# A change to a kernel

A Trainium2 kernel in Tile. Each change is traced through the code before it is run; then its result is given, and at the end why.

## The inputs

From the reference program:

~~~python
D_MODEL = 1024
BATCH = 1
SEQ = 1024
DEPTH = 2
N_META = 16
NORM_EPS = 1e-6
SSM_D_INNER = 2 * D_MODEL
SSM_HEAD_DIM = 64
SSM_HEADS = SSM_D_INNER // SSM_HEAD_DIM
SSM_GROUPS = 4
SSM_HEADS_PER_GROUP = SSM_HEADS // SSM_GROUPS
SSM_STATE = 128
SSM_CONV = 4
SSM_CHUNK = 256
SSM_CONV_DIM = SSM_D_INNER + 2 * SSM_GROUPS * SSM_STATE
SSM_IN_DIM = SSM_D_INNER + SSM_CONV_DIM + SSM_HEADS
SB_HEAD_DIM = 64
SB_HEADS = D_MODEL // SB_HEAD_DIM
SB_WIDTH = SB_HEADS * SB_HEAD_DIM
SB_Q_BLOCK = 128
D_FF = 256 * ((8 * D_MODEL // 3 + 255) // 256)
FFN_CONV = 3
kernel_name = 'hybrid_ssd_stickbreaking_yoco'
_drawn_inputs = setup_inputs
def setup_inputs(seed: int = 0) -> dict:
    key = jax.random.key(seed)
    ks = jax.random.split(key, 32)
    n_a = DEPTH // 2
    n_b = DEPTH - n_a
    f32 = jnp.float32
    def nrm(k, shape, scale):
        return jax.random.normal(k, shape, f32) * scale
    def gain(k, shape):
        return 1.0 + 0.02 * jax.random.normal(k, shape, f32)
    dt0 = jnp.exp(jax.random.uniform(ks[6], (n_a, SSM_HEADS), f32, np.log(1e-3), np.log(1e-1)))
    dt_bias = dt0 + jnp.log(-jnp.expm1(-dt0))
    return {
        'x': jax.random.normal(ks[0], (BATCH, SEQ, D_MODEL), f32),
        'meta_tokens': nrm(ks[1], (N_META, D_MODEL), 1.0),
        'ssd_norm': gain(ks[2], (n_a, D_MODEL)),
        'ssd_w_in': nrm(ks[3], (n_a, D_MODEL, SSM_IN_DIM), D_MODEL ** -0.5),
        'ssd_conv_w': nrm(ks[4], (n_a, SSM_CONV, SSM_CONV_DIM), SSM_CONV ** -0.5),
        'ssd_conv_b': nrm(ks[5], (n_a, SSM_CONV_DIM), 0.02),
        'ssd_dt_bias': dt_bias,
        'ssd_a_log': jnp.log(jax.random.uniform(ks[7], (n_a, SSM_HEADS), f32, 1.0, 16.0)),
        'ssd_d_skip': jax.random.uniform(ks[8], (n_a, SSM_HEADS), f32, 0.5, 1.5),
        'ssd_gate_norm': gain(ks[9], (n_a, SSM_D_INNER)),
        'ssd_w_out': nrm(ks[10], (n_a, SSM_D_INNER, D_MODEL), SSM_D_INNER ** -0.5),
        'kv_norm': gain(ks[11], (D_MODEL,)),
        'w_kv': nrm(ks[12], (D_MODEL, 2 * SB_WIDTH), D_MODEL ** -0.5),
        'sb_norm': gain(ks[13], (n_b, D_MODEL)),
        'sb_w_q': nrm(ks[14], (n_b, D_MODEL, SB_WIDTH), D_MODEL ** -0.5),
        'sb_w_o': nrm(ks[15], (n_b, SB_WIDTH, D_MODEL), SB_WIDTH ** -0.5),
        'ffn_norm': gain(ks[16], (DEPTH, D_MODEL)),
        'ffn_w_up': nrm(ks[17], (DEPTH, D_MODEL, 2 * D_FF), D_MODEL ** -0.5),
        'ffn_conv_w': nrm(ks[18], (DEPTH, FFN_CONV, 2 * D_FF), FFN_CONV ** -0.5),
        'ffn_conv_b': nrm(ks[19], (DEPTH, 2 * D_FF), 0.02),
        'ffn_w_down': nrm(ks[20], (DEPTH, D_FF, D_MODEL), D_FF ** -0.5),
        'final_norm': gain(ks[21], (D_MODEL,)),
    }
def setup_inputs(seed=0):
    import zlib
    import numpy as np
    out = dict(_drawn_inputs(seed))
    spreads = {}
    factors = {'ssd_gate_norm': 3.409,
     'kv_norm': 6.223,
     'sb_norm': 8.0,
     'ffn_norm': 3.678,
     'ffn_conv_b': 3.706,
     'final_norm': 2.754}
    for name, (base, spread) in spreads.items():
        noise = np.random.default_rng([zlib.crc32(name.encode()), seed]).standard_normal(out[name].shape)
        drawn = base * np.exp(spread * noise) if base else spread * noise
        out[name] = jnp.asarray(drawn.astype(out[name].dtype))
    for name, factor in factors.items():
        out[name] = (out[name] * factor).astype(out[name].dtype)
    return out
~~~

## The kernel

This version passes the check below.

~~~python
from contextlib import ExitStack
import concourse.bass as bass
import concourse.tile as tile
from concourse import mybir
from concourse._compat import with_exitstack
F32 = mybir.dt.float32
F32R = mybir.dt.float32r
AF = mybir.ActivationFunctionType
ALU = mybir.AluOpType
P = 128
D = 1024
KD = D // P
META = 16
SEQ = 1024
L = META + SEQ
EPS = 1e-6
CB = 116
CH = [(c * CB, min(CB, L - c * CB)) for c in range(9)]
TT = [(0, 348), (348, 348), (696, 344)]
TW = 352
HALO = 4
GROUPS = 4
GH = 8
HEADS = GROUPS * GH
DI = 2048
ST = 128
FF = 2816
KF = FF // P
PAIRS = 8
SCALE = 0.125
NEG = -1.0e30
_PAR = {}
_n = 0
for _name, _w in (
    ("ssd_norm", KD), ("ffn_norm0", KD), ("ffn_norm1", KD), ("kv_norm", KD), ("sb_norm", KD), ("final_norm", KD),
    ("gate_norm", 16), ("ssd_conv_b", 24), ("ssd_conv_w", 24 * 4),
    ("ffn_conv_b0", 44), ("ffn_conv_b1", 44), ("ffn_conv_w0", 44 * 3), ("ffn_conv_w1", 44 * 3),
):
    _PAR[_name] = (_n, _w)
    _n += _w
NPAR = _n
class Trunk:
    def __init__(self, ctx, tc, a):
        self.tc, self.nc, self.a = tc, tc.nc, a
        nc = self.nc
        self.cp = ctx.enter_context(tc.tile_pool(name="cp", bufs=1))
        self.tp = ctx.enter_context(tc.tile_pool(name="tp", bufs=84))
        self.up = ctx.enter_context(tc.tile_pool(name="up", bufs=8))
        self.wp = ctx.enter_context(tc.tile_pool(name="wp", bufs=3))
        self.mp = ctx.enter_context(tc.tile_pool(name="mp", bufs=4, space=bass.MemoryType.PSUM))
        self.sp = ctx.enter_context(tc.tile_pool(name="sp", bufs=4, space=bass.MemoryType.PSUM))
        self.dp = ctx.enter_context(tc.tile_pool(name="dp", bufs=1, space=bass.MemoryType.DRAM))
        self.n = 0
        self.consts()
    def nm(self, s):
        self.n += 1
        return f"{s}_{self.n}"
    def T(self, s, dt=F32):
        return self.tp.tile([P, TW], dt, tag="T", name=self.nm(s))
    def tmp(self, s):
        return self.up.tile([P, TW], F32, tag="U", name=self.nm(s))
    def mm(self, s="mm"):
        return self.mp.tile([P, 512], F32, tag="mm", name=self.nm(s))
    def sm(self, s="sm"):
        return self.sp.tile([P, 512], F32, tag="sm", name=self.nm(s))
    def par(self, name, i=0, w=1):
        o, _ = _PAR[name]
        return self.params[:, o + i : o + i + w]
    def consts(self):
        nc, cp = self.nc, self.cp
        self.params = cp.tile([P, NPAR], F32, tag="params", name="params")
        nc.gpsimd.dma_start(self.params, self.a["params"])
        self.ident = cp.tile([P, P], F32, tag="ident", name="ident")
        nc.gpsimd.memset(self.ident, 0.0)
        nc.gpsimd.affine_select(out=self.ident, in_=self.ident, compare_op=ALU.not_equal, fill=1.0, base=0,
                                pattern=[[-1, P]], channel_multiplier=1)
        self.mean_d = cp.tile([P, P], F32, tag="mean_d", name="mean_d")
        nc.vector.memset(self.mean_d, 1.0 / D)
        self.mean_g = cp.tile([P, P], F32, tag="mean_g", name="mean_g")
        nc.vector.memset(self.mean_g, GROUPS / DI)
        self.one = cp.tile([P, 1], F32, tag="one", name="one")
        nc.vector.memset(self.one, 1.0)
        self.zero = cp.tile([P, HALO], F32, tag="zero", name="zero")
        nc.vector.memset(self.zero, 0.0)
        self.dmask = cp.tile([P, CB], F32, tag="dmask", name="dmask")
        nc.gpsimd.memset(self.dmask, 0.0)
        nc.gpsimd.affine_select(out=self.dmask, in_=self.dmask, compare_op=ALU.is_ge, fill=NEG, base=0,
                                pattern=[[1, CB]], channel_multiplier=-1)
        self.seen = cp.tile([P, CB], F32, tag="seen", name="seen")
        nc.gpsimd.memset(self.seen, 1.0)
        nc.gpsimd.affine_select(out=self.seen, in_=self.seen, compare_op=ALU.is_gt, fill=0.0, base=0,
                                pattern=[[-1, CB]], channel_multiplier=1)
        self.unseen = cp.tile([P, CB], F32, tag="unseen", name="unseen")
        nc.gpsimd.memset(self.unseen, 0.0)
        nc.gpsimd.affine_select(out=self.unseen, in_=self.unseen, compare_op=ALU.is_gt, fill=1.0, base=0,
                                pattern=[[-1, CB]], channel_multiplier=1)
    def load_w(self, src, n, gain=None, pool=None, tags=("wh", "wl"), bufs=None):
        nc = self.nc
        pool = pool or self.wp
        w32 = self.wp.tile([P, 1024], F32, tag="w32", name=self.nm("w32"))
        nc.sync.dma_start(w32[:, :n], src)
        if gain is not None:
            v = w32[:, :n].rearrange("p (k c) -> p k c", k=KD)
            g = gain.unsqueeze(2).to_broadcast([P, KD, n // KD])
            nc.gpsimd.tensor_tensor(v, v, g, op=ALU.mult)
        wh = pool.tile([P, 1024], F32R, tag=tags[0], name=self.nm("wh"))
        wl = pool.tile([P, 1024], F32R, tag=tags[1], name=self.nm("wl"))
        nc.scalar.activation(wh[:, :n], w32[:, :n], AF.Copy)
        nc.vector.tensor_tensor(wl[:, :n], w32[:, :n], wh[:, :n].bitcast(F32), op=ALU.subtract)
        return wh, wl
    def mm3(self, out, wh, wl, uh, ul, first, last):
        mm = self.nc.tensor.matmul
        mm(out, wh, uh, start=first, stop=False)
        mm(out, wh, ul, start=False, stop=False)
        mm(out, wl, uh, start=False, stop=last)
    def split(self, t, n, s):
        nc = self.nc
        hi, lo = self.T(s + "h", F32R), self.T(s + "l", F32R)
        nc.scalar.activation(hi[:, :n], t[:, :n], AF.Copy)
        nc.vector.tensor_tensor(lo[:, :n], t[:, :n], hi[:, :n].bitcast(F32), op=ALU.subtract)
        return hi, lo
    def rstd(self, acc, n, mean):
        nc = self.nc
        ps = self.sm("ms")
        nc.tensor.matmul(ps[:, :n], mean, acc[:, :n], start=True, stop=True)
        y, b = self.tmp("y"), acc
        nc.scalar.activation(y[:, :n], ps[:, :n], AF.Ln)
        nc.scalar.activation(y[:, :n], y[:, :n], AF.Exp, scale=-0.5)
        nc.vector.tensor_tensor(b[:, :n], y[:, :n], y[:, :n], op=ALU.mult)
        nc.vector.tensor_tensor(b[:, :n], b[:, :n], ps[:, :n], op=ALU.mult)
        nc.vector.tensor_scalar(b[:, :n], b[:, :n], -0.5, 1.5, op0=ALU.mult, op1=ALU.add)
        nc.vector.tensor_tensor(y[:, :n], y[:, :n], b[:, :n], op=ALU.mult)
        return y
    def square_sum(self, tiles, n, width):
        nc = self.nc
        acc = None
        for i, t in enumerate(tiles):
            q = self.tmp("sq")
            nc.scalar.activation(q[:, :n], t[:, :n], AF.Square)
            if i == 0:
                acc = q
            elif i == 1:
                nc.vector.scalar_tensor_tensor(acc[:, :n], acc[:, :n], EPS * width / P, q[:, :n], op0=ALU.add, op1=ALU.add)
            else:
                nc.vector.tensor_tensor(acc[:, :n], acc[:, :n], q[:, :n], op=ALU.add)
        return acc
    def norm(self, h, j, gain, prev, halo=True):
        nc = self.nc
        n = TT[j][1]
        r = self.rstd(self.square_sum([h[k][j] for k in range(KD)], n, D), n, self.mean_d)
        out = []
        for k in range(KD):
            u = self.tmp("u")
            if gain is None:
                nc.vector.tensor_tensor(u[:, :n], h[k][j][:, :n], r[:, :n], op=ALU.mult)
            else:
                nc.vector.scalar_tensor_tensor(u[:, :n], h[k][j][:, :n], self.par(gain, k), r[:, :n], op0=ALU.mult, op1=ALU.mult)
            hi, lo = self.T("uh", F32R), self.T("ul", F32R)
            if halo:
                for t, i in ((hi, 0), (lo, 1)):
                    src = self.zero if j == 0 else prev[k][i][:, TT[j - 1][1] : TT[j - 1][1] + HALO].bitcast(F32)
                    nc.scalar.activation(t[:, :HALO], src, AF.Copy)
            nc.scalar.activation(hi[:, HALO : HALO + n], u[:, :n], AF.Copy)
            nc.vector.tensor_tensor(lo[:, HALO : HALO + n], u[:, :n], hi[:, HALO : HALO + n].bitcast(F32), op=ALU.subtract)
            out.append((hi, lo))
        return out
    def project(self, w, u, j, halo, m=P, kb=KD):
        n = TT[j][1]
        ps = self.mm()
        o, e = HALO - halo, HALO + n
        for k in range(kb):
            hi, lo = u[j][k]
            self.mm3(ps[:m, : halo + n], w[0][:, k * m : k * m + m], w[1][:, k * m : k * m + m], hi[:, o:e], lo[:, o:e], k == 0, k == kb - 1)
        return ps
    def conv(self, ps, out, n, taps, halo, wcol, bcol):
        nc = self.nc
        o = halo - taps + 1
        nc.scalar.activation(out, ps[:, o : o + n], AF.Identity, scale=wcol(0), bias=bcol)
        for i in range(1, taps):
            nc.vector.scalar_tensor_tensor(out, ps[:, o + i : o + i + n], wcol(i), out, op0=ALU.mult, op1=ALU.add)
    def load_x(self, pool):
        nc, a = self.nc, self.a
        h = [[None] * 3 for _ in range(KD)]
        for j in range(3):
            xs = []
            for c in range(3 * j, 3 * j + 3):
                t0, n = CH[c]
                xt = pool.tile([P, 1024], F32, tag="D", name=self.nm("xin"))
                if c == 0:
                    nc.sync.dma_start(xt[:META, :], a["meta"])
                    nc.scalar.dma_start(xt[META:n, :], a["x"][: n - META, :])
                else:
                    (nc.sync if c % 2 else nc.scalar).dma_start(xt[:n, :], a["x"][t0 - META : t0 - META + n, :])
                xs.append(xt)
            for k in range(KD):
                ps = self.mm("xT")
                for i in range(3):
                    n = CH[3 * j + i][1]
                    nc.tensor.transpose(ps[:, i * CB : i * CB + n], xs[i][:n, k * P : k * P + P], self.ident[:n, :n])
                t = self.T("h")
                n = TT[j][1]
                if k % 2:
                    nc.scalar.activation(t[:, :n], ps[:, :n], AF.Copy)
                else:
                    nc.vector.tensor_copy(t[:, :n], ps[:, :n])
                h[k][j] = t
        return h
    def spill(self, tiles, name, js=range(3)):
        d = self.dp.tile([len(tiles), P, L], F32, tag=name, name=name)
        for j in js:
            self.spill_tile(tiles, d, j)
        return d
    def spill_tile(self, tiles, d, j):
        t0, n = TT[j]
        for k in range(len(tiles)):
            self.nc.gpsimd.dma_start(d[k, :, t0 : t0 + n], tiles[k][j][:, :n])
    def fetch(self, d, k, j, s):
        t0, n = TT[j]
        t = self.T(s)
        self.nc.sync.dma_start(t[:, :n], d[k, :, t0 : t0 + n])
        return t
    def accumulate(self, h, f, j, w, ks):
        n = TT[j][1]
        ps = self.mm("acc")
        for i, (wt, (hi, lo)) in enumerate(ks):
            wh, wl = w(i, f)
            self.mm3(ps[:, :n], wh, wl, hi[:, :n], lo[:, :n], i == 0, i == len(ks) - 1)
        self.nc.vector.tensor_tensor(h[f][j][:, :n], h[f][j][:, :n], ps[:, :n], op=ALU.add)
    def dt_rows(self, u, pool):
        nc, cp, a = self.nc, self.cp, self.a
        H = HEADS
        w = self.load_w(a["w_dt"], KD * H)
        def row(s):
            return pool.tile([P, 1044], F32, tag=s, name=self.nm(s), bufs=1)
        v, e, s, q = row("rv"), row("re"), row("rs"), row("rq")
        for j in range(3):
            t0, n = TT[j]
            ps = self.project(w, u, j, 0, m=H)
            nc.scalar.activation(v[:H, t0 : t0 + n], ps[:H, :n], AF.Identity, bias=self.dtb)
        R = slice(0, H), slice(0, L)
        tt, stt, ts = nc.vector.tensor_tensor, nc.vector.scalar_tensor_tensor, nc.vector.tensor_scalar
        stt(e[R], v[R], -1.0, v[R], op0=ALU.mult, op1=ALU.min)
        nc.scalar.activation(e[R], e[R], AF.Exp)
        ts(q[R], e[R], 2.0, None, op0=ALU.add)
        nc.vector.reciprocal(q[R], q[R])
        tt(s[R], e[R], q[R], op=ALU.mult)
        tt(e[R], s[R], s[R], op=ALU.mult)
        ts(q[R], e[R], 1.0 / 17.0, None, op0=ALU.mult)
        for c in (15, 13, 11, 9, 7, 5, 3):
            stt(q[R], q[R], 1.0 / c, e[R], op0=ALU.add, op1=ALU.mult)
        stt(q[R], q[R], 1.0, s[R], op0=ALU.add, op1=ALU.mult)
        ts(q[R], q[R], 2.0, None, op0=ALU.mult)
        stt(v[R], v[R], 0.0, q[R], op0=ALU.max, op1=ALU.add)
        ts(e[R], v[R], self.aneg, None, op0=ALU.mult)
        nc.gpsimd.memset(q[R], 1.0)
        nc.gpsimd.memset(q[:H, 0:L:CB], 0.0)
        nc.vector.tensor_tensor_scan(s[R], q[R], e[R], 0.0, ALU.mult, ALU.add)
        nc.scalar.activation(e[R], s[R], AF.Exp)
        nb = 8 * CB
        end = s[:H, CB - 1 : nb : CB].unsqueeze(2).to_broadcast([H, 8, CB])
        tt(q[:H, :nb].rearrange("h (c l) -> h c l", c=8), end, s[:H, :nb].rearrange("h (c l) -> h c l", c=8), op=ALU.subtract)
        nt = L - nb
        tt(q[:H, nb:L], s[:H, L - 1 : L].to_broadcast([H, nt]), s[:H, nb:L], op=ALU.subtract)
        nc.scalar.activation(q[R], q[R], AF.Exp)
        tt(q[R], q[R], v[R], op=ALU.mult)
        last = pool.tile([H, 8], F32, tag="rlast", name="rlast", bufs=1)
        nc.vector.tensor_copy(last, e[:H, CB - 1 : nb : CB])
        self.acs_d = self.dp.tile([H, L], F32, tag="acs_d", name="acs_d")
        self.ea_d = self.dp.tile([H, L], F32, tag="ea_d", name="ea_d")
        cd_d = self.dp.tile([H, 8], F32, tag="cd_d", name="cd_d")
        nc.gpsimd.dma_start(self.acs_d, s[R])
        nc.gpsimd.dma_start(self.ea_d, e[R])
        nc.gpsimd.dma_start(cd_d, last)
        self.cd = cp.tile([P, H, 8], F32, tag="cd", name="cd")
        nc.gpsimd.dma_start(self.cd, cd_d.unsqueeze(0).to_broadcast([P, H, 8]))
        self.cols = cp.tile([P, 9, 3, H], F32, tag="cols", name="cols")
        for c, (t0, n) in enumerate(CH):
            ps = self.sm("cols")
            for i, src in enumerate((v, s, q)):
                nc.tensor.transpose(ps[:n, i * H : i * H + H], src[:H, t0 : t0 + n], self.ident[:H, :H])
            nc.vector.tensor_copy(self.cols[:n, c].rearrange("p i h -> p (i h)"), ps[:n, : 3 * H])
    def in_block(self, u, col, cv):
        nc = self.nc
        w = self.load_w(self.a["w_in"][col // P], D)
        out = []
        for j in range(3):
            n = TT[j][1]
            ps = self.project(w, u, j, HALO)
            t = self.T("xbc")
            self.conv(ps, t[:, :n], n, 4, HALO, lambda i: self.par("ssd_conv_w", cv * 4 + i), self.par("ssd_conv_b", cv))
            nc.scalar.activation(t[:, :n], t[:, :n], AF.Silu)
            out.append(t)
        return out
    def in_group(self, u, g):
        x = [self.in_block(u, DI + (4 * g + q) * P, 4 * g + q) for q in range(4)]
        b = self.in_block(u, 2 * DI + g * P, 16 + g)
        c = self.in_block(u, 2 * DI + (GROUPS + g) * P, 20 + g)
        return x, b, c
    def ssd(self, g, x, bt, ct, pool):
        nc = self.nc
        h0 = GH * g
        tt = nc.vector.tensor_tensor
        state = None
        for c, (t0, n) in enumerate(CH):
            j, o = c // 3, (c % 3) * CB
            e = o + n
            dk = pool.tile([P, 1024], F32, tag="D", name=self.nm("D"))
            dk = dk[:n, : GH * n].rearrange("p (h l) -> p h l", h=GH)
            nc.sync.dma_start(dk, self.acs_d[h0 : h0 + GH, t0 : t0 + n].unsqueeze(0).to_broadcast([n, GH, n]))
            acs = self.cols[:n, c, 1, h0 : h0 + GH]
            for i in range(GH):
                nc.vector.scalar_tensor_tensor(dk[:, i, :], dk[:, i, :], acs[:, i : i + 1], self.dmask[:n, :n], op0=ALU.subtract, op1=ALU.min)
            nc.scalar.activation(dk, dk, AF.Exp)
            pcb = self.sm("cb")
            nc.tensor.matmul(pcb[:n, :n], bt[j][:, o:e], ct[j][:, o:e], start=True, stop=True)
            tt(dk, dk, pcb[:n, :n].unsqueeze(1).to_broadcast([n, GH, n]), op=ALU.mult)
            if c:
                ce = pool.tile([P, GH * CB], F32, tag="E", name=self.nm("E"), bufs=2)
                ce = ce[:, : GH * n].rearrange("p (h l) -> p h l", h=GH)
                nc.sync.dma_start(ce, self.ea_d[h0 : h0 + GH, t0 : t0 + n].unsqueeze(0).to_broadcast([P, GH, n]))
                nc.gpsimd.tensor_tensor(ce, ce, ct[j][:, o:e].unsqueeze(1).to_broadcast([P, GH, n]), op=ALU.mult)
            px = self.sm("px")
            for q in range(4):
                nc.tensor.transpose(px[:n, q * P : q * P + P], x[q][j][:, o:e], self.ident)
            px = px[:n].rearrange("p (h d) -> p h d", h=GH)
            xdt = pool.tile([P, GH, 64], F32, tag="xdt", name=self.nm("xdt"), bufs=2)
            tt(xdt[:n], px, self.cols[:n, c, 0, h0 : h0 + GH].unsqueeze(2).to_broadcast([n, GH, 64]), op=ALU.mult)
            py = self.sm("y")
            for i in range(GH):
                q, r = i // 2, 64 * (i % 2)
                y = py[r : r + 64, q * CB : q * CB + n]
                nc.tensor.matmul(y, xdt[:n, i, :], dk[:, i, :], start=True, stop=c == 0)
                if c:
                    nc.tensor.matmul(y, state[:, i, :], ce[:, i, :], start=False, stop=True)
            if c < 8:
                xde = pool.tile([P, GH, 64], F32, tag="xde", name=self.nm("xde"), bufs=2)
                tt(xde[:n], px, self.cols[:n, c, 2, h0 : h0 + GH].unsqueeze(2).to_broadcast([n, GH, 64]), op=ALU.mult)
                pb = self.sm("pb")
                nc.tensor.transpose(pb[:n, :P], bt[j][:, o:e], self.ident)
                bk = pool.tile([P, P], F32, tag="bk", name=self.nm("bk"), bufs=2)
                nc.scalar.activation(bk[:n], pb[:n, :P], AF.Copy)
                ps = self.sm("S")
                nc.tensor.matmul(ps, bk[:n], xde[:n].rearrange("p h d -> p (h d)"), start=True, stop=True)
                new = pool.tile([P, GH, 64], F32, tag="state", name=self.nm("state"), bufs=2)
                psv = ps.rearrange("p (h d) -> p h d", h=GH)
                if c == 0:
                    nc.scalar.activation(new, psv, AF.Copy)
                else:
                    tt(new, state, self.cd[:, h0 : h0 + GH, c].unsqueeze(2).to_broadcast([P, GH, 64]), op=ALU.mult)
                    tt(new, new, psv, op=ALU.add)
                state = new
            for q in range(4):
                nc.vector.scalar_tensor_tensor(x[q][j][:, o:e], x[q][j][:, o:e], self.dskip[:, 4 * g + q : 4 * g + q + 1],
                                               py[:, q * CB : q * CB + n], op0=ALU.mult, op1=ALU.add)
    def gate(self, u, g, x):
        nc = self.nc
        tt = nc.vector.tensor_tensor
        acc = [None] * 3
        for q in range(4):
            w = self.load_w(self.a["w_in"][4 * g + q], D)
            for j in range(3):
                n = TT[j][1]
                ps = self.project(w, u, j, 0)
                z = self.tmp("z")
                nc.scalar.activation(z[:, :n], ps[:, :n], AF.Silu)
                xq = x[q][j]
                tt(xq[:, :n], xq[:, :n], z[:, :n], op=ALU.mult)
                nc.scalar.activation(z[:, :n], xq[:, :n], AF.Square)
                if q == 0:
                    acc[j] = z
                elif q == 1:
                    nc.vector.scalar_tensor_tensor(acc[j][:, :n], acc[j][:, :n], EPS * (DI // GROUPS) / P, z[:, :n], op0=ALU.add, op1=ALU.add)
                else:
                    tt(acc[j][:, :n], acc[j][:, :n], z[:, :n], op=ALU.add)
        for j in range(3):
            n = TT[j][1]
            r = self.rstd(acc[j], n, self.mean_g)
            for q in range(4):
                nc.vector.scalar_tensor_tensor(x[q][j][:, :n], x[q][j][:, :n], self.par("gate_norm", 4 * g + q), r[:, :n], op0=ALU.mult, op1=ALU.mult)
    def mixer(self, pool, fpool):
        nc, cp, a = self.nc, self.cp, self.a
        self.dtb = cp.tile([HEADS, 1], F32, tag="dtb", name="dtb")
        nc.gpsimd.dma_start(self.dtb, a["dt_bias"])
        self.aneg = cp.tile([HEADS, 1], F32, tag="aneg", name="aneg")
        nc.gpsimd.dma_start(self.aneg, a["a_log"])
        nc.scalar.activation(self.aneg, self.aneg, AF.Exp)
        nc.vector.tensor_scalar(self.aneg, self.aneg, -1.0, None, op0=ALU.mult)
        self.dskip = cp.tile([P, 16], F32, tag="dskip", name="dskip")
        for i in range(2):
            nc.gpsimd.dma_start(self.dskip[64 * i : 64 * i + 64, :], a["d_skip"][i].unsqueeze(0).to_broadcast([64, 16]))
        with self.tc.tile_pool(name="start", bufs=3) as pool:
            h = self.load_x(pool)
            u = []
            for j in range(3):
                u.append(self.norm(h, j, "ssd_norm", u[-1] if j else None))
            hd = self.spill(h, "h0_d")
            self.dt_rows(u, pool)
        with self.tc.tile_pool(name="ssd", bufs=3) as pool:
            ys, yd = [None] * 4, [None] * 4
            xbc = self.in_group(u, 0)
            for g in range(GROUPS):
                self.ssd(g, *xbc, pool)
                ys[g] = xbc[0]
                if g < 3:
                    xbc = self.in_group(u, g + 1)
                self.gate(u, g, ys[g])
                if g < 2:
                    yd[g] = self.spill(ys[g], f"y{g}_d")
        return hd, ys, yd
    def out_proj(self, hd, ys, yd, fpool):
        a = self.a
        h = [[None] * 3 for _ in range(KD)]
        for g in range(3):
            ops = [[None] * 4 for _ in range(3)]
            for j in range(3):
                for q in range(4):
                    t = self.fetch(yd[g], q, j, "y") if yd[g] is not None else ys[g][q][j]
                    ops[j][q] = self.split(t, TT[j][1], "y")
            for f in range(KD):
                w = self.load_w(a["w_out_f"][g, f], 4 * P)
                for j in range(3):
                    if g == 0:
                        h[f][j] = self.fetch(hd, f, j, "h")
                    self.accumulate(h, f, j, lambda i, f: (w[0][:, i * P : i * P + P], w[1][:, i * P : i * P + P]),
                                    [(None, ops[j][q]) for q in range(4)])
        ops = [[self.split(ys[3][q][j], TT[j][1], "y") for q in range(4)] for j in range(3)]
        u = []
        for half in range(2):
            ws = [self.load_wd(a["w_out"][12 + 2 * half + i], fpool) for i in range(2)]
            for j in range(3):
                for f in range(KD):
                    self.accumulate(h, f, j, lambda i, f: (ws[i][0][:, f * P : f * P + P], ws[i][1][:, f * P : f * P + P]),
                                    [(None, ops[j][2 * half + i]) for i in range(2)])
                if half == 1:
                    u.append(self.norm(h, j, "ffn_norm0", u[-1] if j else None))
        return h, u
    def load_wd(self, src, fpool):
        return self.load_w(src, D, pool=fpool, tags=("wdh", "wdl"))
    def ffn(self, layer, h, u, fpool, after):
        nc, a = self.nc, self.a
        cw, cb = f"ffn_conv_w{layer}", f"ffn_conv_b{layer}"
        res = []
        for s in range(KF // 2):
            gv = []
            for b in (2 * s, 2 * s + 1):
                wg = self.load_w(a["w_up"][layer, b], D)
                wv = self.load_w(a["w_up"][layer, KF + b], D)
                tiles = []
                for j in range(3):
                    n = TT[j][1]
                    pg = self.project(wg, u, j, 2)
                    tg = self.tmp("g")
                    self.conv(pg, tg[:, :n], n, 3, 2, lambda i: self.par(cw, b * 3 + i), self.par(cb, b))
                    nc.scalar.activation(tg[:, :n], tg[:, :n], AF.Silu)
                    pv = self.project(wv, u, j, 2)
                    tv = self.tmp("v")
                    self.conv(pv, tv[:, :n], n, 3, 2, lambda i: self.par(cw, (KF + b) * 3 + i), self.par(cb, KF + b))
                    nc.vector.tensor_tensor(tg[:, :n], tg[:, :n], tv[:, :n], op=ALU.mult)
                    hi = self.T("gh", F32R)
                    lo = fpool.tile([P, TW], F32R, tag="gl", name=self.nm("gl"), bufs=8)
                    nc.scalar.activation(hi[:, :n], tg[:, :n], AF.Copy)
                    nc.vector.tensor_tensor(lo[:, :n], tg[:, :n], hi[:, :n].bitcast(F32), op=ALU.subtract)
                    tiles.append((hi, lo))
                gv.append(tiles)
            ws = [self.load_wd(a["w_down"][layer, 2 * s + i], fpool) for i in range(2)]
            for j in range(3):
                for f in range(KD):
                    self.accumulate(h, f, j, lambda i, f: (ws[i][0][:, f * P : f * P + P], ws[i][1][:, f * P : f * P + P]),
                                    [(None, gv[i][j]) for i in range(2)])
                if s == KF // 2 - 1:
                    res.append(after(j, res))
        return res
    def qkv(self, u, p, pool):
        nc, a = self.nc, self.a
        sub = ALU.subtract
        kv = self.par("kv_norm", 0, KD)
        w = self.load_w(a["w_kv"][p], D, gain=kv)
        ks = [[], []]
        for j in range(3):
            n = TT[j][1]
            ps = self.project(w, u, j, 0)
            for i in range(2):
                t = self.T("k", F32R)
                r, s = slice(64 * i, 64 * i + 64), slice(64 - 64 * i, 128 - 64 * i)
                nc.scalar.activation(t[r, :n], ps[r, :n], AF.Copy)
                nc.vector.tensor_tensor(t[s, :n], ps[r, :n], t[r, :n].bitcast(F32), op=sub)
                ks[i].append(t)
        w = self.load_w(a["w_q"][p], D, gain=self.par("sb_norm", 0, KD))
        q = []
        for j in range(3):
            n = TT[j][1]
            ps = self.project(w, u, j, 0)
            t = self.T("q")
            nc.scalar.activation(t[:, :n], ps[:, :n], AF.Copy)
            q.append(t)
        w = self.load_w(a["w_kv"][PAIRS + p], D, gain=kv)
        v = pool.tile([P, 9, P], F32, tag="v", name=self.nm("v"), bufs=2)
        for j in range(3):
            n = TT[j][1]
            ps = self.project(w, u, j, 0)
            t = self.tmp("v")
            nc.vector.tensor_copy(t[:, :n], ps[:, :n])
            pv = self.sm("pv")
            for i in range(3):
                c = 3 * j + i
                m = CH[c][1]
                nc.tensor.transpose(pv[:m, i * P : i * P + P], t[:, i * CB : i * CB + m], self.ident)
            if j < 2:
                nc.vector.tensor_copy(v[:CB, 3 * j : 3 * j + 3].rearrange("p c d -> p (c d)"), pv[:CB, : 3 * P])
            else:
                nc.vector.tensor_copy(v[:CB, 6:8].rearrange("p c d -> p (c d)"), pv[:CB, : 2 * P])
                nc.vector.tensor_copy(v[: CH[8][1], 8], pv[: CH[8][1], 2 * P : 3 * P])
        return ks, q, v
    def attend(self, ks, q, v, pool):
        nc = self.nc
        tt = nc.vector.tensor_tensor
        out = []
        for i, (t0, nt) in enumerate(CH):
            j, o = i // 3, (i % 3) * CB
            S = t0 + nt
            if i % 3 == 0:
                out.append(self.T("o"))
            wts = []
            for a in range(2):
                r = slice(64 * a, 64 * a + 64)
                qs = pool.tile([P, 2, CB], F32R, tag="qs", name=self.nm("qs"), bufs=4)
                qt = q[j][r, o : o + nt]
                nc.scalar.activation(qs[0:64, 0, :nt], qt, AF.Copy)
                nc.scalar.activation(qs[64:128, 0, :nt], qt, AF.Copy)
                tt(qs[0:64, 1, :nt], qt, qs[r, 0, :nt].bitcast(F32), op=ALU.subtract)
                tt(qs[64:128, 1, :nt], qt, qs[r, 0, :nt].bitcast(F32), op=ALU.subtract)
                kp = pool.tile([P, L + 1], F32, tag="kp", name=self.nm("kp"), bufs=2)
                bt = pool.tile([P, L], F32, tag="bt", name=self.nm("bt"), bufs=2)
                nc.gpsimd.memset(kp[:nt, S : S + 1], 1.0)
                for jj in range(j + 1):
                    s0 = TT[jj][0]
                    m = min(TT[jj][1], S - s0)
                    ps = self.mm("lg")
                    nc.tensor.matmul(ps[:nt, :m], qs[:, 0, :nt], ks[a][jj][:, :m], start=True, stop=False)
                    nc.tensor.matmul(ps[:nt, :m], qs[:, 1, :nt], ks[a][jj][:, :m], start=False, stop=True)
                    nc.scalar.activation(kp[:nt, s0 : s0 + m], ps[:nt, :m], AF.Sigmoid, scale=-SCALE)
                    nc.scalar.activation(bt[:nt, s0 : s0 + m], ps[:nt, :m], AF.Sigmoid, scale=SCALE)
                tt(kp[:nt, t0:S], kp[:nt, t0:S], self.unseen[:nt, :nt], op=ALU.max)
                tt(bt[:nt, t0:S], bt[:nt, t0:S], self.seen[:nt, :nt], op=ALU.min)
                rev = kp[:nt, 0:S][:, ::-1]
                nc.vector.tensor_tensor_scan(rev, rev, self.one[:nt].to_broadcast([nt, S]), 1.0, ALU.mult, ALU.mult)
                tt(bt[:nt, :S], bt[:nt, :S], kp[:nt, 1 : S + 1], op=ALU.mult)
                wts.append(bt)
            po = self.sm("po")
            for c0 in range(0, i + 1, 4):
                cs = range(c0, min(c0 + 4, i + 1))
                wt = []
                for a in range(2):
                    pt = self.sm("wT")
                    for c in cs:
                        s0, ns = CH[c]
                        nc.tensor.transpose(pt[:ns, (c - c0) * CB : (c - c0) * CB + nt], wts[a][:nt, s0 : s0 + ns], self.ident[:nt, :nt])
                    t = pool.tile([P, 4, CB], F32, tag="wt", name=self.nm("wt"), bufs=3)
                    ns = CH[cs[-1]][1] if len(cs) == 1 else CB
                    src = pt[:ns, : len(cs) * CB].rearrange("p (c t) -> p c t", t=CB)[:, :, :nt]
                    if a:
                        nc.vector.tensor_copy(t[:ns, : len(cs), :nt], src)
                    else:
                        nc.scalar.activation(t[:ns, : len(cs), :nt], src, AF.Copy)
                    wt.append(t)
                for c in cs:
                    ns = CH[c][1]
                    for a in range(2):
                        nc.tensor.matmul(po[64 * a : 64 * a + 64, :nt], v[:ns, c, 64 * a : 64 * a + 64], wt[a][:ns, c - c0, :nt],
                                         start=c == 0, stop=c == i)
            nc.scalar.activation(out[j][:, o : o + nt], po[:, :nt], AF.Copy)
        return out
    def attention(self, u, pool):
        outs = []
        cur = self.qkv(u, 0, pool)
        for p in range(PAIRS):
            outs.append(self.attend(*cur, pool))
            if p + 1 < PAIRS:
                cur = self.qkv(u, p + 1, pool)
        return outs
    def o_proj(self, hd, outs):
        a = self.a
        h = [[None] * 3 for _ in range(KD)]
        ops = [[None] * PAIRS for _ in range(3)]
        first = PAIRS - 2
        for p in range(first):
            for j in range(3):
                ops[j][p] = self.split(outs[p][j], TT[j][1], "o")
        for f in range(KD):
            w = self.load_w(a["w_o_f"][f], first * P)
            for j in range(3):
                h[f][j] = self.fetch(hd, f, j, "h")
                self.accumulate(h, f, j, lambda i, f: (w[0][:, i * P : i * P + P], w[1][:, i * P : i * P + P]),
                                [(None, ops[j][p]) for p in range(first)])
        for p in range(first, PAIRS):
            for j in range(3):
                ops[j][p] = self.split(outs[p][j], TT[j][1], "o")
        ws = [self.load_w(a["w_o"][first + i], D) for i in range(2)]
        u = []
        for j in range(3):
            for f in range(KD):
                self.accumulate(h, f, j, lambda i, f: (ws[i][0][:, f * P : f * P + P], ws[i][1][:, f * P : f * P + P]),
                                [(None, ops[j][first + i]) for i in range(2)])
            u.append(self.norm(h, j, "ffn_norm1", u[-1] if j else None))
        return h, u
    def finish(self, h, j):
        nc, out = self.nc, self.a["out"]
        n = TT[j][1]
        r = self.rstd(self.square_sum([h[k][j] for k in range(KD)], n, D), n, self.mean_d)
        for k in range(KD):
            t = h[k][j]
            nc.vector.scalar_tensor_tensor(t[:, :n], t[:, :n], self.par("final_norm", k), r[:, :n], op0=ALU.mult, op1=ALU.mult)
        for i in range(3):
            c = 3 * j + i
            t0, m = CH[c]
            y = self.wp.tile([P, 1024], F32, tag="w32", name=self.nm("y"))
            for b in range(2):
                ps = self.sm("fin")
                for k in range(4):
                    nc.tensor.transpose(ps[:m, k * P : k * P + P], h[4 * b + k][j][:, i * CB : i * CB + m], self.ident)
                if b:
                    nc.scalar.activation(y[:m, 512:], ps[:m], AF.Copy)
                else:
                    nc.vector.tensor_copy(y[:m, :512], ps[:m])
            s = META if c == 0 else 0
            nc.sync.dma_start(out[t0 + s - META : t0 + m - META, :], y[s:m, :])
    def run(self):
        tc = self.tc
        hd, ys, yd = self.mixer(None, None)
        with tc.tile_pool(name="ff0", bufs=3) as fpool:
            h, u = self.out_proj(hd, ys, yd, fpool)
            h1 = self.dp.tile([KD, P, L], F32, tag="h1_d", name="h1_d")
            def to_attention(j, res):
                u = self.norm(h, j, None, None, halo=False)
                self.spill_tile(h, h1, j)
                return u
            u = self.ffn(0, h, u, fpool, to_attention)
        with tc.tile_pool(name="att", bufs=2) as pool:
            outs = self.attention(u, pool)
        with tc.tile_pool(name="ff1", bufs=3) as fpool:
            h, u = self.o_proj(h1, outs)
            self.ffn(1, h, u, fpool, lambda j, res: self.finish(h, j))
@with_exitstack
def trunk_kernel(ctx: ExitStack, tc: tile.TileContext, a):
    Trunk(ctx, tc, a).run()
def _layout(i):
    import numpy as np
    def cols(v):
        return np.ascontiguousarray(v.reshape(-1, P).T)
    def conv(w):
        return np.ascontiguousarray(w.reshape(w.shape[0], -1, P).transpose(2, 1, 0)).reshape(P, -1)
    def blocks(w):
        k, f = w.shape
        return np.ascontiguousarray(w.reshape(k // P, P, f // P, P).transpose(2, 1, 0, 3)).reshape(f // P, P, -1)
    w_in = i["ssd_w_in"][0]
    w_out = i["ssd_w_out"][0]
    w_o = i["sb_w_o"][0]
    params = np.concatenate([
        cols(i["ssd_norm"][0]), cols(i["ffn_norm"][0]), cols(i["ffn_norm"][1]), cols(i["kv_norm"]), cols(i["sb_norm"][0]),
        cols(i["final_norm"]), cols(i["ssd_gate_norm"][0]), cols(i["ssd_conv_b"][0]), conv(i["ssd_conv_w"][0]),
        cols(i["ffn_conv_b"][0]), cols(i["ffn_conv_b"][1]), conv(i["ffn_conv_w"][0]), conv(i["ffn_conv_w"][1]),
    ], axis=1)
    c = np.ascontiguousarray
    return {
        "x": c(i["x"][0]),
        "meta": c(i["meta_tokens"]),
        "params": c(params),
        "w_in": blocks(w_in[:, : 2 * DI + 2 * GROUPS * ST]) if False else blocks(w_in[:, : w_in.shape[1] - HEADS]),
        "w_dt": c(w_in[:, -HEADS:].reshape(KD, P, HEADS).transpose(1, 0, 2)).reshape(P, -1),
        "dt_bias": c(i["ssd_dt_bias"][0][:, None]),
        "a_log": c(i["ssd_a_log"][0][:, None]),
        "d_skip": c(i["ssd_d_skip"][0].reshape(16, 2).T),
        "w_out_f": c(w_out[: 12 * P].reshape(3, 4, P, KD, P).transpose(0, 3, 2, 1, 4)).reshape(3, KD, P, -1),
        "w_out": c(w_out.reshape(16, P, D)),
        "w_kv": blocks(i["w_kv"]),
        "w_q": blocks(i["sb_w_q"][0]),
        "w_o_f": c(w_o[: 6 * P].reshape(6, P, KD, P).transpose(2, 1, 0, 3)).reshape(KD, P, -1),
        "w_o": c(w_o.reshape(8, P, D)),
        "w_up": c(np.stack([blocks(i["ffn_w_up"][0]), blocks(i["ffn_w_up"][1])])),
        "w_down": c(i["ffn_w_down"].reshape(2, KF, P, D)),
    }
def kernel(**inputs):
    import numpy as np
    import concourse.bacc as bacc
    from concourse.bass_utils import run_bass_kernel_spmd
    arrays = _layout({k: np.asarray(v) for k, v in inputs.items()})
    nc = bacc.Bacc("TRN2", target_bir_lowering=False, num_devices=1)
    a = {k: nc.dram_tensor(f"in_{k}", v.shape, mybir.dt.from_np(v.dtype), kind="ExternalInput").ap() for k, v in arrays.items()}
    a["out"] = nc.dram_tensor("out_0", (SEQ, D), F32, kind="ExternalOutput").ap()
    with tile.TileContext(nc) as tc:
        trunk_kernel(tc, a)
    r = run_bass_kernel_spmd(nc, [{f"in_{k}": v for k, v in arrays.items()}], core_ids=[0])
    return r.results[0]["out_0"].reshape(1, SEQ, D)
~~~

## The check

Each version is built for the chip and then run in the instruction-level simulator with its race detector on. The run must end, and the outputs must be finite and agree with the reference within bounds. A version can fail by a data race, a semaphore race, a deadlock, NaN or inf, wrong values, a read of memory that it has not written, or a refusal by the build. The simulator fills memory that was never written with NaN and refuses most reads of bytes that still belong to an earlier tile. Tile gives a tile its slot at its first write; tiles of one tag take their slots in the order in which the code first writes them, while other ready work may be reordered; a deadlock over slots is found when the kernel is built. The race detector takes semaphore waits and drains, with what follows from them, as order. Queue order serves between TensorE's matmuls and transposes, except in the row-tile case below; on another engine it does not order a compute instruction's write after an earlier compute instruction's read, whatever the distance. It also counts as data races, when nothing orders them, two engines on one PSUM bank and 32-partition quadrant, reads included; two matmuls from different row tiles of one tiling mode into one bank and quadrant; and two Pool instructions in which different Q7 cores both read or both write the same 16 partitions, the cores being counted from each operand's start partition. A wait on an engine's compute instruction covers its earlier compute instructions. Most reads of SBUF or PSUM bytes last written under another tensor's name are refused, padding included.

## Change 1, to the kernel above

~~~diff
--- before.py
+++ after.py
@@ -28,7 +28,6 @@
 KF = FF // P
 PAIRS = 8
 SCALE = 0.125
-NEG = -1.0e30
 _PAR = {}
 _n = 0
 for _name, _w in (
@@ -82,9 +81,9 @@
         nc.vector.memset(self.one, 1.0)
         self.zero = cp.tile([P, HALO], F32, tag="zero", name="zero")
         nc.vector.memset(self.zero, 0.0)
-        self.dmask = cp.tile([P, CB], F32, tag="dmask", name="dmask")
-        nc.gpsimd.memset(self.dmask, 0.0)
-        nc.gpsimd.affine_select(out=self.dmask, in_=self.dmask, compare_op=ALU.is_ge, fill=NEG, base=0,
+        self.past = cp.tile([P, CB], F32, tag="past", name="past")
+        nc.gpsimd.memset(self.past, 1.0)
+        nc.gpsimd.affine_select(out=self.past, in_=self.past, compare_op=ALU.is_ge, fill=0.0, base=0,
                                 pattern=[[1, CB]], channel_multiplier=-1)
         self.seen = cp.tile([P, CB], F32, tag="seen", name="seen")
         nc.gpsimd.memset(self.seen, 1.0)
@@ -106,7 +105,7 @@
         wh = pool.tile([P, 1024], F32R, tag=tags[0], name=self.nm("wh"))
         wl = pool.tile([P, 1024], F32R, tag=tags[1], name=self.nm("wl"))
         nc.scalar.activation(wh[:, :n], w32[:, :n], AF.Copy)
-        nc.vector.tensor_tensor(wl[:, :n], w32[:, :n], wh[:, :n].bitcast(F32), op=ALU.subtract)
+        nc.gpsimd.tensor_tensor(wl[:, :n], w32[:, :n], wh[:, :n].bitcast(F32), op=ALU.subtract)
         return wh, wl
     def mm3(self, out, wh, wl, uh, ul, first, last):
         mm = self.nc.tensor.matmul
@@ -262,7 +261,6 @@
         nt = L - nb
         tt(q[:H, nb:L], s[:H, L - 1 : L].to_broadcast([H, nt]), s[:H, nb:L], op=ALU.subtract)
         nc.scalar.activation(q[R], q[R], AF.Exp)
-        tt(q[R], q[R], v[R], op=ALU.mult)
         last = pool.tile([H, 8], F32, tag="rlast", name="rlast", bufs=1)
         nc.vector.tensor_copy(last, e[:H, CB - 1 : nb : CB])
         self.acs_d = self.dp.tile([H, L], F32, tag="acs_d", name="acs_d")
@@ -308,12 +306,14 @@
             dk = dk[:n, : GH * n].rearrange("p (h l) -> p h l", h=GH)
             nc.sync.dma_start(dk, self.acs_d[h0 : h0 + GH, t0 : t0 + n].unsqueeze(0).to_broadcast([n, GH, n]))
             acs = self.cols[:n, c, 1, h0 : h0 + GH]
-            for i in range(GH):
-                nc.vector.scalar_tensor_tensor(dk[:, i, :], dk[:, i, :], acs[:, i : i + 1], self.dmask[:n, :n], op0=ALU.subtract, op1=ALU.min)
+            nc.gpsimd.tensor_tensor(dk, dk, acs.unsqueeze(2).to_broadcast([n, GH, n]), op=ALU.subtract)
+            nc.vector.tensor_scalar(dk, dk, 0.0, None, op0=ALU.min)
             nc.scalar.activation(dk, dk, AF.Exp)
             pcb = self.sm("cb")
             nc.tensor.matmul(pcb[:n, :n], bt[j][:, o:e], ct[j][:, o:e], start=True, stop=True)
-            tt(dk, dk, pcb[:n, :n].unsqueeze(1).to_broadcast([n, GH, n]), op=ALU.mult)
+            cbm = pool.tile([P, CB], F32, tag="cbm", name=self.nm("cbm"), bufs=2)
+            tt(cbm[:n, :n], pcb[:n, :n], self.past[:n, :n], op=ALU.mult)
+            tt(dk, dk, cbm[:n, :n].unsqueeze(1).to_broadcast([n, GH, n]), op=ALU.mult)
             if c:
                 ce = pool.tile([P, GH * CB], F32, tag="E", name=self.nm("E"), bufs=2)
                 ce = ce[:, : GH * n].rearrange("p (h l) -> p h l", h=GH)
@@ -334,7 +334,7 @@
                     nc.tensor.matmul(y, state[:, i, :], ce[:, i, :], start=False, stop=True)
             if c < 8:
                 xde = pool.tile([P, GH, 64], F32, tag="xde", name=self.nm("xde"), bufs=2)
-                tt(xde[:n], px, self.cols[:n, c, 2, h0 : h0 + GH].unsqueeze(2).to_broadcast([n, GH, 64]), op=ALU.mult)
+                nc.gpsimd.tensor_tensor(xde[:n], xdt[:n], self.cols[:n, c, 2, h0 : h0 + GH].unsqueeze(2).to_broadcast([n, GH, 64]), op=ALU.mult)
                 pb = self.sm("pb")
                 nc.tensor.transpose(pb[:n, :P], bt[j][:, o:e], self.ident)
                 bk = pool.tile([P, P], F32, tag="bk", name=self.nm("bk"), bufs=2)
@@ -346,7 +346,7 @@
                 if c == 0:
                     nc.scalar.activation(new, psv, AF.Copy)
                 else:
-                    tt(new, state, self.cd[:, h0 : h0 + GH, c].unsqueeze(2).to_broadcast([P, GH, 64]), op=ALU.mult)
+                    nc.gpsimd.tensor_tensor(new, state, self.cd[:, h0 : h0 + GH, c].unsqueeze(2).to_broadcast([P, GH, 64]), op=ALU.mult)
                     tt(new, new, psv, op=ALU.add)
                 state = new
             for q in range(4):
~~~

### Trace

1. Inventory of the hunks.
 - `NEG` is deleted.
 - `self.dmask` becomes `self.past`: same shape [128, 116], constant pool, base 1.0 and fill 0.0.
 - In `load_w` the `wl` subtract moves from the Vector engine to Pool. Tags `wh`, `wl`, `wdh`, `wdl` keep their shapes.
 - In `dt_rows`, `q *= v` is gone, so `cols` index 2 changes meaning.
 - In `ssd`, eight `scalar_tensor_tensor` become one Pool subtract plus one Vector `min` with 0.
 - New tag `cbm`, 2 slots of [128, 116], holds the masked C·B product.
 - `xde` is formed on Pool from `xdt` instead of from PSUM `px`.
 - The state decay `state * cd` moves to Pool.

2. Names. Does anything still read `NEG` or `self.dmask`? The only fill that used `NEG` was the replaced one; `seen` and `unseen` use 1.0 and 0.0. `dmask` had one reader, the removed line in `ssd`. `self.past` is written in `consts()`, called in the constructor before any `ssd`. It collides with no method.

3. Mask orientation. `pattern=[[1, CB]], channel_multiplier=-1` gives l − p at column l, partition p. With `is_ge`, l ≥ p keeps 1.0 and l < p becomes 0.0. In `dk` the partition is the source row s (subtracted `acs` comes from `cols[:n, ...]`), and the free index is l. The matmul `bt` as stationary and `ct` as moving gives `pcb[s, l]`. So entries with l ≥ s survive, diagonal included, as the old mask did: there it was 0 for l ≥ s and −1e30 otherwise.

4. Can the upper part blow up? `s` is a scan of `v * aneg`, with `aneg` negative and v a softplus, so it falls within a chunk. For l ≥ s the difference is ≤ 0 and `min(·, 0)` leaves it. For l < s, for instance s=100, l=0, it is positive, perhaps hundreds; `nc.vector.tensor_scalar(dk, dk, 0.0, None, op0=ALU.min)` makes it 0 before `Exp`, giving 1. Then 1 · cbm = 1 · (pcb · 0) = 0. Both factors are finite, so no inf times 0. The min precedes the exp, which closes the question.

5. Broadcast shapes. `acs` is [n, 8]; `unsqueeze(2).to_broadcast([n, GH, n])` fits `dk` [n, 8, n]. At c=0, n=116; c=4, n=116; c=8, n=112, where `dk` is the first 896 columns, all filled by the DMA. `cbm[:n, :n]` is written over exactly what is read, and `past[:n, :n]` is wholly written. No column of `cbm` beyond n is touched at c=8.

6. The moved factor. Formerly xde = px · (exp(end−s) · v). Now `xdt` = px · `cols[...,0,...]`, where index 0 is the transposed `v`, and xde = xdt · exp(end−s). Equal up to rounding. Does another reader need the old `q`? After the `Exp`, `q` goes only into `for i, src in enumerate((v, s, q))`, and index 2 is read only at `xde`. `q` for columns 928 to 1039 is written by `tt(q[:H, nb:L], ...)` and transposed but unused by `c < 8`. `v` is not overwritten after `stt(v[R], v[R], 0.0, ...)`. The arithmetic holds.

7. State. At c=0 `new` is a copy. At c=1, Pool writes `new` (slot 1) from `state` (slot 0) and `cd[:, h0:h0+8, 1]`, then Vector adds `psv` in place. At c=2 `new` needs slot 0, last read by c=1's Pool multiply and by the c=1 matmuls with `state[:, i, :]`, both earlier in the code. Pool multiply to Vector add is a cross-engine dependency on one tile, tracked as such. At c=7 the last state is written and c=8 reads it. No cycle arises.

8. Pool legality. The Trainium skill's page on PSUM says GpSimd cannot touch it. New Pool operands: `dk`, `acs` (constant pool), `xde`, `xdt`, `cols`, `new`, `state`, `cd`, `w32`, `wh`, `wl`. All are SBUF. `pcb` is read by `tt`, which is Vector, and `psv` also by Vector. The Vector `cbm` product has one PSUM input and one SBUF input. Stepped and zero-step operands such as `cd` with step 8 are in-partition steps.

9. Pool against Pool. The GPSIMD page of the Trainium skill warns that core k may start the next instruction while others finish. In `load_w` with a gain, `nc.gpsimd.tensor_tensor(v, v, g, ...)` writes w32 and the later Pool subtract reads w32. Both start at partition 0, so each core meets its own 16 partitions; besides, the subtract depends on `wh`, made by the Scalar engine after the gain multiply. `ce`, `xde`, `new` and `dk` start at partition 0 as well. Neither core overlap nor a stale read turns up.

10. Is `wl` still right? w32 − hi in fp32, stored as float32r, is the same expression. The Pool elementwise path computes in fp32. The Trainium skill does not single out float32r output on Pool; the output is still declared `F32R`, so the matmul operands keep their dtype. A faint doubt on a builder check is left.

11. Space, in bytes per partition.
 - Constants: about 9.8K. `T`: 84·1408 = 118272. `U`: 11264. `wp`: 9·4096 = 36864.
 - `ssd` was D 12288 + E 7424 + xdt 4096 + xde 4096 + bk 1024 + state 4096 = 33024; adding `cbm` at 2·464 = 928 gives 33952, or 33984 padded to 32.
 - `ff0` already holds 6·4096 + 8·1408 = 35840 over the same outer pools, more than 33984. The constant pool is unchanged in size, so `ssd` fits wherever `ff0` fits.

12. Slots. `wl` first writes now wait on the Pool queue, but each needs only releases of tiles three earlier, whose readers precede it in the code. In `ffn` two pairs of `wh/wl` and two of `wdh/wdl` are live against 3 slots. `xdt`, two slots, gains a Pool reader in the same trip. `cbm` is consumed by the next Vector line. PSUM `px` now has one reader fewer. No slot wait points forward.

13. Overlap inside one instruction. `dk` on Pool and on Vector is in place with identical patterns, so even a 2-port mode writes only what it read at that position. This is not the partial overlap the Vector page warns about.

14. Weighing. No step leads to a fault. The riskiest new access is Pool writing `new` ahead of `tt(new, new, psv, op=ALU.add)`, closed by the tracked tile dependency of step 7; next is the unmasked positive difference, closed by the `min` before `Exp`. Small residue rests on the float32r write from Pool. The forecast is that the version passes.

Verdict before the run: it passes the check (chance of passing: 93 in 100).

### Result

The version passed the check.

## Why change 1 passed

A near version produced NaN or inf:

~~~text
NonfiniteError: dt.float32@D_431_2819_set:[[1024, 116], [1, 928]]_acted has 1253 nonfinite elements, 1.163978894173603%
~~~

From that version to this one:

~~~diff
--- before.py
+++ after.py
@@ -308,4 +308,5 @@
             acs = self.cols[:n, c, 1, h0 : h0 + GH]
             nc.gpsimd.tensor_tensor(dk, dk, acs.unsqueeze(2).to_broadcast([n, GH, n]), op=ALU.subtract)
+            nc.vector.tensor_scalar(dk, dk, 0.0, None, op0=ALU.min)
             nc.scalar.activation(dk, dk, AF.Exp)
             pcb = self.sm("cb")
@@ -313,5 +314,5 @@
             cbm = pool.tile([P, CB], F32, tag="cbm", name=self.nm("cbm"), bufs=2)
             tt(cbm[:n, :n], pcb[:n, :n], self.past[:n, :n], op=ALU.mult)
-            nc.vector.scalar_tensor_tensor(dk, dk, 1.0, cbm[:n, :n].unsqueeze(1).to_broadcast([n, GH, n]), op0=ALU.min, op1=ALU.mult)
+            tt(dk, dk, cbm[:n, :n].unsqueeze(1).to_broadcast([n, GH, n]), op=ALU.mult)
             if c:
                 ce = pool.tile([P, GH * CB], F32, tag="E", name=self.nm("E"), bufs=2)
~~~

The easiest place to break is the half of `dk` where the column l is below the partition s. `acs` falls along a chunk, because `s` is a scan of `v * aneg` with `aneg` negative, so there the difference is positive. The removed code held it down with `self.dmask` and `op1=ALU.min`. The new `past` mask acts only on the C·B product, after the exponential, so it cannot protect `Exp`.

`nc.vector.tensor_scalar(dk, dk, 0.0, None, op0=ALU.min)` before `nc.scalar.activation(dk, dk, AF.Exp)` does. It leaves the l ≥ s entries alone and makes the others at most 0, so `Exp` gives at most 1, and the zeros of `cbm` then remove them.

The near version lacked that line and took the minimum with 1.0 afterwards, in the multiply by `cbm`. Its message names a float32 `D` tile, 116 rows of 928 elements, with the suffix `_acted`: the output of `Exp`, with 1253 of 107648 elements nonfinite, the stated 1.164%. Inf from large positive arguments is the likely content. The run stopped on that intermediate, before a later minimum could count. That nonfinite values on the way fail the run is shown by this message; the stated check lists NaN or inf as a failure and names only the outputs as having to be finite. Whether the late minimum would have given right values on a chip is not run.

The other factor is sound too: `xdt` already carries `v`, and column set 2 now holds only the exponential, so `xde` keeps its value.

The trace in hindsight. The forecast was right. Step 4 decided it: it saw the positive differences at l < s and closed them with the minimum placed before `Exp`, which is exactly what the near version lacked. Its "perhaps hundreds" was an estimate, and the near run confirms that at least some entries leave the float32 range. Steps 3 and 6 correctly carry the mask direction and the moved factor `v`. The space sum of step 11 recounts to 33984 against 35840 bytes. The result settles, for build and simulator, the doubt of step 10 over Pool writing a float32r tile; it settles nothing about the chip. No step rested on left-out lines.

To carry over. When a mask is moved from before an exponential to after it, check that the entries to be masked are still bounded before the exponential, since zeroing or clamping them later comes after the overflow.
